# A change to a kernel

A Trainium2 kernel in raw Bass. Each change is traced through the code before it is run; then its result is given, and at the end why.

## The inputs

From the reference program:

~~~python
D_MODEL = 1024
BATCH = 1
SEQ = 128
DEPTH = 2
DEC_BATCH = 1
DEC_SEQ = 2048
PAST_LEN = 256
GRID_W = 64
N_MIXERS = 2
N_ATTN_LAYERS = (DEPTH + 1) // 2
N_MLSTM_LAYERS = DEPTH // 2
HEAD_DIM = 64
N_HEADS = D_MODEL // HEAD_DIM
N_KV_HEADS = N_HEADS // 4
GROUP = N_HEADS // N_KV_HEADS
WINDOW = 128
QBLK = 128
KWIN = QBLK + 2 * WINDOW
ROPE_BASE = 10000.0
ATTN_Q_DIM = N_HEADS * HEAD_DIM
ATTN_KV_DIM = N_KV_HEADS * HEAD_DIM
ATTN_IN_DIM = 2 * ATTN_Q_DIM + 2 * ATTN_KV_DIM
M_HEADS = 8
M_HD = D_MODEL // M_HEADS
M_DIM = M_HEADS * M_HD
M_CHUNK = 64
M_IN_DIM = 5 * M_DIM + 4 * M_HEADS
EPS = 1e-6
kernel_name = 'hybrid_dit_swa_mlstm_step'
_drawn_inputs = setup_inputs
def setup_inputs(seed: int = 0) -> dict:
    key = jax.random.key(seed)
    ks = jax.random.split(key, 24)
    def nrm(k, shape, s):
        return s * jax.random.normal(k, shape, dtype=jnp.float32)
    D = D_MODEL
    i_bias = nrm(ks[19], (N_MLSTM_LAYERS, 2, M_HEADS), 0.1)
    f_bias = 3.0 + nrm(ks[20], (N_MLSTM_LAYERS, 2, M_HEADS), 0.5)
    b_gates = jnp.stack([i_bias[:, 0], f_bias[:, 0], i_bias[:, 1], f_bias[:, 1]], axis=1).reshape(N_MLSTM_LAYERS, 4 * M_HEADS)
    return {
        'x_prompt': nrm(ks[0], (BATCH, SEQ, D), 1.0),
        'x_sample': nrm(ks[1], (DEC_BATCH, DEC_SEQ, D), 1.0),
        'cache_k': nrm(ks[2], (DEC_BATCH, N_ATTN_LAYERS, PAST_LEN, N_KV_HEADS, HEAD_DIM), 1.0),
        'cache_v': nrm(ks[3], (DEC_BATCH, N_ATTN_LAYERS, PAST_LEN, N_KV_HEADS, HEAD_DIM), 1.0),
        'state_C': nrm(ks[4], (DEC_BATCH, N_MLSTM_LAYERS, 2, M_HEADS, M_HD, M_HD), 0.5),
        'state_n': nrm(ks[5], (DEC_BATCH, N_MLSTM_LAYERS, 2, M_HEADS, M_HD), 0.5),
        'state_m': nrm(ks[6], (DEC_BATCH, N_MLSTM_LAYERS, 2, M_HEADS), 0.5),
        'c': nrm(ks[7], (DEC_BATCH, D), 1.0),
        'c_ctx': nrm(ks[8], (D,), 1.0),
        'attn_norm_w': 1.0 + nrm(ks[9], (N_ATTN_LAYERS, D), 0.02),
        'attn_ada_w': nrm(ks[10], (N_ATTN_LAYERS, D, 3 * D), 0.5 * D ** -0.5),
        'attn_ada_b': nrm(ks[11], (N_ATTN_LAYERS, 3 * D), 0.02),
        'attn_w_in': nrm(ks[12], (N_ATTN_LAYERS, D, ATTN_IN_DIM), D ** -0.5),
        'attn_sink': nrm(ks[13], (N_ATTN_LAYERS, N_HEADS), 0.5),
        'attn_w_out': nrm(ks[14], (N_ATTN_LAYERS, ATTN_Q_DIM, D), ATTN_Q_DIM ** -0.5),
        'mlstm_norm_w': 1.0 + nrm(ks[15], (N_MLSTM_LAYERS, D), 0.02),
        'mlstm_ada_w': nrm(ks[16], (N_MLSTM_LAYERS, D, 3 * D), 0.5 * D ** -0.5),
        'mlstm_ada_b': nrm(ks[17], (N_MLSTM_LAYERS, 3 * D), 0.02),
        'mlstm_w_in': nrm(ks[18], (N_MLSTM_LAYERS, D, M_IN_DIM), D ** -0.5),
        'mlstm_b_gates': b_gates,
        'mlstm_w_out': nrm(ks[21], (N_MLSTM_LAYERS, M_DIM, D), M_DIM ** -0.5),
        'final_norm_w': 1.0 + nrm(ks[22], (D,), 0.02),
    }
def setup_inputs(seed=0):
    import zlib
    import numpy as np
    out = dict(_drawn_inputs(seed))
    spreads = {}
    factors = {'state_m': 11.548,
     'attn_norm_w': 2.898,
     'attn_sink': 64.0,
     'final_norm_w': 21.443,
     'cache_k': 8.0,
     'cache_v': 8.0,
     'state_C': 3.294,
     'state_n': 3.922}
    for name, (base, spread) in spreads.items():
        noise = np.random.default_rng([zlib.crc32(name.encode()), seed]).standard_normal(out[name].shape)
        drawn = base * np.exp(spread * noise) if base else spread * noise
        out[name] = __import__('jax').numpy.asarray(drawn.astype(out[name].dtype))
    for name, factor in factors.items():
        out[name] = (out[name] * factor).astype(out[name].dtype)
    return out
~~~

## The kernel

This version passes the check below. Parts that the changes do not touch are left out, as marked.

~~~python
import math
from contextlib import ExitStack
import concourse.bass as bass
from concourse import mybir
F32 = mybir.dt.float32
F32R = mybir.dt.float32r
BF16 = mybir.dt.bfloat16
ALU = mybir.AluOpType
ACT = mybir.ActivationFunctionType
AX = mybir.AxisListType
ds = bass.ds
P = 128
D = 1024
KT = D // P
SAMPLE = 2048
NS = SAMPLE // P
CTX = NS
NT = NS + 1
T = NT * P
PAST = 256
HD = 64
# ... lines 22 to 29 left out
KLAT = PAST
# ... lines 31 to 61 left out
def settle(E, eng):
    eng.sem_inc(E.s_tick, 1)
def first_stage(E, s_first_lo):
    nc = E.nc
    tiles_only, gate_take, columns, late = (Shelf(nc, E.attn_where + x) for x in (0, 18432, 22528, 32000))
    sem = lambda n: E.semaphore(n)
# ... lines 68 to 70 left out
    s_exp, s_silu, s_sel, s_vec, s_vecs = (sem(x) for x in (
        "cond_exp", "cond_silu", "row_sum_selector", "vec_turned", "vec_copied"))
    s_ck, s_ckt, s_ckc, s_cko = (sem(x) for x in ("ck_loaded", "ck_turned", "ck_copied", "ck_stored"))
    s_ada = [sem(f"ada_loaded{j}") for j in range(6)]
    s_prod, s_row, s_gsum, s_grow, s_gst, s_turned, s_mod = (sem(x) for x in (
# ... lines 76 to 79 left out
    s_sq, s_std, s_rs, s_xn, s_tp, s_ha, s_hd, s_hi, s_lo = (sem(x) for x in (
# ... lines 81 to 85 left out
    htmp = [columns(f"htmp{j}", [P, KT, P]) for j in range(2)]
    pair = [E.arena[:, 3:7, :].rearrange("p a (b m) -> p (a b) m", m=512), late("ada1", [P, KT, 512])[:, :, :]]
    unborn = [t[:, :, x * P:(x + 4) * P] for t in (E.h_full, E.h_hi_full) for x in (8, 12)]
    ada = pair + unborn + [pair[j] for j in (0, 1, 0, 1, 1, 1)]
# ... lines 90 to 92 left out
    vecs = columns("vecs", [P, 48])
    sel = columns("sel", [P, 2])
    rows = [E.arena[:, 7, j * 512:(j + 1) * 512] for j in range(2)]
# ... lines 96 to 103 left out
    xb = own + unwritten + own + [spot] + own[0:2]
    ckt = E.h_hi_full[:, :, CTX * P:T].rearrange("p (h x) t -> p h x t", x=2)
    modps, vecps = [E.bank[0][:, 480 + j * 2 * KT:480 + (j + 1) * 2 * KT] for j in range(2)], E.bank[6]
    row_bank = lambda n: E.bank[2 + n % 2] if n < 4 else E.bank[2]
    hbank = [E.bank[4:6], E.bank[6:8]]
    x_src = lambda n: E.a["x_prompt"][0] if n == CTX else E.x_tile(n)
    cond_of = lambda n: 1 if n == CTX else 0
# ... lines 111 to 116 stand in the diff
                   8: [(1, 0, 0, 2)], 9: [(1, 0, 2, 7)], 10: [(1, 0, 7, 8), (1, 1, 0, 2)], 11: [(1, 1, 2, 6)],
                   12: [(1, 1, 6, 8)], 13: [(2, None, 0, 3)], 14: [(2, None, 3, 8)]}
    def load_chunk(sp, n):
        layer, c = n // 6, n % 6
# ... lines 121 to 127 stand in the diff
        sp.wait_ge(s_tp, n - 9 if n < 14 else n - 4)
        load_tile(sp, n)
    def load_bias(sp, layer):
        b = E.a["attn_ada_b"] if layer == 0 else E.a["mlstm_ada_b"]
        for r in range(2):
            sp.dma_start(gbias[layer][r:r + 1, :], b[:, 2 * D:3 * D]).then_inc(s_bias, 16)
    def sync(sp):
# ... lines 135 to 171 left out
    def load_mask(sp):
        sp.dma_start(E.wmask[:, :], E.a["window_mask"]).then_inc(s_wmask, 16)
    def sync_last(sp):
        sp.wait_ge(s_grow, 4)
        sp.dma_start(E.gates_dram[1], grow[1]).then_inc(s_gst, 16)
        sp.wait_ge(s_gst, 32)
# ... lines 178 to 183 stand in the diff
            pool.wait_ge(s_xn, min(n + 3, NT))
# ... lines 185 to 191 stand in the diff
                pool.tensor_copy(w_hi[:, :, :], raw[:, :, :]).then_inc(s_whi, 1)
    def scalar(act):
        with nc.allow_non_contiguous_dma(reason="short vectors"):
            act.dma_start(cnd[:, 0, :], E.a["c"].rearrange("a (p k) -> p (a k)", k=KT)).then_inc(s_cond, 16)
            act.dma_start(cnd[:, 1, :], E.a["c_ctx"].rearrange("(p k) -> p k", k=KT)).then_inc(s_cond, 16)
            act.dma_start(E.ident[:, :], E.a["ident"]).then_inc(s_ident, 16)
# ... lines 198 to 202 left out
        act.activation(cnd_e[:, :, :], cnd[:, :, :], ACT.Exp, scale=-1.0).then_inc(s_exp, 1)
        def stats(n):
# ... lines 205 to 207 left out
            act.activation(std[:, n:n + 1], ss[:, n:n + 1], ACT.Sqrt, bias=E.eps[:, 0:1], scale=1.0 / D).then_inc(s_std, 1)
        load_tile(act, 0)
        def copy_rows(n):
            act.wait_ge(s_prod, n + 1)
            if is_gate(n - 2):
                act.wait_ge(s_gsum, gate_no(n - 2) + 1)
            else:
                act.wait_ge(s_turned, turn_no(n - 2) + 1)
            act.copy(rows[n % 2][:, :], row_bank(n)[:, :]).then_inc(s_row, 1)
        def cached_keys(x):
# ... lines 218 to 236 stand in the diff
                copy_rows(CHUNK_BEHIND[n + 1])
            if n in (3, 4):
                cached_keys(n - 3)
        return copy_rows
    def vector(dve):
        dve.memset(silu[:, :, :], 0.0).then_inc(s_silu, 1)
# ... lines 243 to 245 left out
        dve.tensor_scalar(cnd_e[:, :, :], cnd_e[:, :, :], 1.0, None, ALU.add).then_inc(s_silu, 1)
# ... lines 247 to 249 left out
        dve.tensor_tensor(silu[:, :, 0:2].rearrange("p k c -> p c k"), cnd[:, :, :], cnd_e[:, :, :], ALU.mult).then_inc(s_silu, 1)
        dve.wait_ge(s_ident, 16)
        dve.tensor_reduce(sel[:, :], E.ident[:, :].rearrange("p (g r) -> p r g", g=4)[:, 0:2, :], AX.X, ALU.add).then_inc(s_sel, 1)
# ... lines 253 to 255 left out
        def scaled(n):
            reciprocal(n)
            dve.wait_ge(s_rs, n + 1)
            dve.tensor_scalar(xb[n], xb[n], rs[:, n:n + 1], None, ALU.mult).then_inc(s_xn, 1)
        def copy_rows(n):
            dve.wait_ge(s_prod, n + 1)
            if n >= 2:
                if is_gate(n - 2):
                    dve.wait_ge(s_gsum, gate_no(n - 2) + 1)
                else:
                    dve.wait_ge(s_turned, turn_no(n - 2) + 1)
            dve.tensor_copy(rows[n % 2][:, :], row_bank(n)[:, :]).then_inc(s_row, 1)
        def gate_row(n):
            layer = n // 6
            dve.wait_ge(s_gsum, gate_no(n) + 1)
# ... lines 271 to 315 stand in the diff
                scaled(n + 2)
            if n == 1:
                dve.wait_ge(s_whi, 1)
                dve.tensor_tensor(w_lo[:, :, :], raw[:, :, :], w_hi[:, :, :], ALU.subtract).then_inc(s_first_lo, 2)
            if n in (5, 8):
                gate_row(4 if n == 5 else 5)
        low_part(NT - 1)
        return copy_rows, gate_row, mods
    def turn_of(pe, n):
        layer, c = n // 6, n % 6
        pe.wait_ge(s_row, n + 1)
        if is_gate(n):
# ... lines 328 to 341 stand in the diff
                pe.wait_ge(s_grow, gate_no(n - 1) + 1)
# ... lines 343 to 348 stand in the diff
        ins.then_inc(s_prod, 1)
    def tensor(pe, first_keys):
        chunk, turn = (lambda n: chunk_of(pe, n)), (lambda n: turn_of(pe, n))
        def transposes(n):
            pe.wait_ge(s_xn, n + 1)
            if n >= 2:
                pe.wait_ge(s_ha, n - 1)
                pe.wait_ge(s_hd, n - 1)
            for k in range(KT):
                last = pe.transpose(hbank[n % 2][k // 4][:, (k % 4) * P:(k % 4 + 1) * P],
                                    xb[n][:, k * P:(k + 1) * P], E.ident[:, :])
            last.then_inc(s_tp, 1)
# ... lines 361 to 367 left out
        pe.wait_ge(s_vecs, 1)
# ... lines 369 to 376 left out
        for t in range(2, NT):
# ... lines 378 to 392 left out
            for g, part, k0, k1 in KEYS_BEHIND.get(t, ()):
                first_keys(g, k0, k1, part)
            if t in CHUNK_BEHIND:
                chunk(CHUNK_BEHIND[t])
    S = Env()
    S.sync, S.sync_ropes, S.sync_last, S.load_chunk, S.load_bias, S.load_mask = sync, sync_ropes, sync_last, load_chunk, load_bias, load_mask
    S.gpsimd, S.scalar, S.vector, S.tensor, S.chunk_of, S.turn_of = gpsimd, scalar, vector, tensor, chunk_of, turn_of
    S.s_prod = s_prod
    S.s_lo, S.s_ha, S.s_hd, S.s_mod, S.s_grow, S.s_gst = s_lo, s_ha, s_hd, s_mod, s_grow, s_gst
    return S
class Projection:
    def __init__(self, E, ctx, tag, blocks_per_iter, buffers=None):
        nc = E.nc
        self.E, self.B = E, blocks_per_iter
        sb = lambda n, s, d=F32: ctx.enter_context(nc.sbuf_tensor(f"{tag}_{n}", s, d))
        sem = lambda n: E.semaphore(f"{tag}_{n}")
# ... lines 409 to 411 left out
        self.s_hi = sem("w_hi_ready")
        self.s_lo = sem("w_lo_ready")
        self.s_used = sem("w_first_half_used")
        self.s_unit = sem("unit_done")
    def sp_load(self, sp, n, pieces):
        sp.wait_ge(self.s_lo, at(n * 2))
        settle(self.E, sp)
# ... lines 419 to 421 left out
    def pool_hi(self, pool, n, loads):
        pool.wait_ge(self.s_raw, at(loads * 16))
        for half in range(2):
# ... lines 425 to 428 left out
            settle(self.E, pool)
            k = slice(4 * half, 4 * half + 4)
            pool.tensor_copy(self.hi[:, k, :], self.raw[:, k, :]).then_inc(self.s_hi, 1)
    def act_hi(self, act, n, loads):
        act.wait_ge(self.s_raw, at(loads * 16))
        for half in range(2):
# ... lines 435 to 438 left out
            k = slice(4 * half, 4 * half + 4)
            act.copy(self.hi[:, k, :], self.raw[:, k, :]).then_inc(self.s_hi, 1)
    def dve_lo(self, dve, n, halves=(0, 1)):
        for half in halves:
            dve.wait_ge(self.s_hi, at(n * 2 + half + 1))
            k = slice(4 * half, 4 * half + 4)
            dve.tensor_tensor(self.lo[:, k, :], self.raw[:, k, :], self.hi[:, k, :],
                              ALU.subtract).then_inc(self.s_lo, 1)
    def pe_unit(self, pe, n, g, bank):
        self.pe_slices(pe, n, g, bank, 0, KT)
    def pe_slices(self, pe, n, g, bank, k0, k1, tiles=None):
        E = self.E
        first, end = GROUPS[g]
        t0, t1 = tiles or (first, end)
        tok = slice(t0 * P, t1 * P)
        out = bank[:, (t0 - first) * P:(t1 - first) * P]
        for k in range(k0, k1):
            if g == 0 and k % 4 == 0:
                pe.wait_ge(self.s_lo, at(n * 2 + k // 4 + 1))
            pe.matmul(out, self.lo[:, k, :], E.h_hi[:, k, tok], start=(k == 0), stop=False)
            pe.matmul(out, self.hi[:, k, :], E.h_lo[:, k, tok], start=False, stop=False)
            ins = pe.matmul(out, self.hi[:, k, :], E.h_hi[:, k, tok], start=False, stop=(k == KT - 1))
            if g == NG - 1 and k == 3:
                ins.then_inc(self.s_used, 1)
        if k1 == KT and t1 == end:
# ... lines 464 to 467 left out
def phase_attn(E):
    nc = E.nc
    SWAP = [(p + 16) % 32 for p in range(32)]
    with ExitStack() as ctx:
        sem = lambda n: E.semaphore(n)
        sb = Shelf(nc, E.attn_where)
        split = lambda name, at0, cols: nc.alloc_sbuf_tensor_at(name, [P, cols], F32R, offset=at0)
# ... lines 475 to 499 left out
        J = Projection(E, ctx, "attn", 5, E.first_w)
# ... lines 501 to 517 left out
        E.og_tile = lambda t, j: t[:, :, (NT - 1 - j) * P:(NT - j) * P]
        early_raw = [E.og_tile(E.h_full, n)[:, 0:KT - 1, :] for n in range(2)]
        early_hi, early_lo = ([E.og_tile(t, n) for n in range(2)] for t in (E.h_hi, E.h_lo))
        s_ogl, s_ohi, s_ewhi, s_eogl, s_ewlo = (sem(x) for x in (
            "early_og_loaded", "early_og_hi", "early_w_hi", "early_og_lo", "early_w_lo"))
        E.w_order = (1, 2, 0, 3, 4, 5, 6, 7)
# ... lines 524 to 539 left out
        PAIRED = 8
# ... lines 541 to 543 left out
        def turned_half(slot, half):
            if slot < PAIRED:
                return E.bank[4 + half][:, slot * HD:(slot + 1) * HD]
            at0 = (slot - PAIRED) * P + half * HD
            return E.bank[7][:, at0:at0 + HD]
# ... lines 549 to 556 left out
        def keys_part(i):
            if i == NG:
                return slice(0, PAST)
            t0, wl, wc = lat_ctx(i)
            return slice(KLAT + t0, KLAT + t0 + wl)
        queries_part = lambda i: slice(i * 512, i * 512 + 512)
# ... lines 563 to 574 left out
        E.count_from_one = count_from_one
        S = first_stage(E, J.s_lo)
        with nc.Block() as block:
            @block.sync
            def _(sp):
# ... lines 580 to 616 left out
                for kv in range(NKV):
# ... lines 618 to 622 left out
                    if kv == 0:
                        sp.wait_ge(S.s_gst, 16)
# ... lines 625 to 675 left out
            def _(pool):
                S.gpsimd(pool)
                pool.sem_inc(J.s_hi, 2)
                def head(kv, last):
                    rope = 0
                    for m, kind in enumerate(kinds):
                        if kind == "g":
                            sub = m // 2 - 1
                            bbase = kv * (2 * NT) + sub * NT
                            def sink_less_max(b):
# ... lines 686 to 688 left out
                                pool.tensor_tensor(sarg[:, b % 2, :], negm[:, b % 2, :],
                                                   sink[:, kv * 4 + 2 * sub:kv * 4 + 2 * sub + 2], ALU.add).then_inc(s_sarg, 1)
                            def scale(r):
# ... lines 692 to 696 left out
                                pool.tensor_tensor(g, g, shuf, ALU.mult).then_inc(s_scaled, 1)
# ... lines 698 to 722 left out
                        for g in range(NG):
# ... lines 724 to 733 left out
                            pool.tensor_tensor(o, o, turned, ALU.add).then_inc(s_rope, 1)
# ... lines 735 to 738 left out
            def _(act):
# ... lines 740 to 744 left out
                for kv in range(NKV):
# ... lines 746 to 761 left out
                    if kv == 0:
                        act.wait_ge(S.s_gst, 16)
# ... lines 764 to 774 left out
                    if kv == 0:
                        act.wait_ge(S.s_prod, 12)
# ... lines 777 to 787 left out
                    for sub in range(2):
# ... lines 789 to 805 left out
                        def exponential(b, hh):
# ... lines 807 to 810 left out
                            act.activation(x, x, ACT.Exp, bias=negm[:, b % 2, hh:hh + 1], scale=-1.0,
# ... lines 812 to 816 left out
                        def gate_tanh(g):
# ... lines 818 to 821 left out
                            act.activation(gth[g % 2][:, 0:w], unit_bank(kv, 2, g)[:, 0:w], ACT.Tanh, scale=0.5).then_inc(s_gth, 1)
# ... lines 823 to 847 left out
            def _(dve):
                copy_rows, gate_row, mods = S.vector(dve)
                dve.wait_ge(s_ready, 1)
                def rope_unit(kv, rope, m, rows, dst, off, req, g):
# ... lines 852 to 858 left out
                    settle(E, dve)
                    dve.stream_shuffle(shuf_of(kv, rope)[0:rows, 0:wl], bank[0:rows, 0:wl], SWAP).then_inc(s_shuf, 1)
                    dve.wait_ge(s_cs[b], at(kv * (16 * (8 - b)) + 16 * (rope // 2 + 1)))
                    ins = dve.tensor_tensor(dst[0:rows, off + t0:off + t0 + wl], bank[0:rows, 0:wl],
                                            cs[b][0:rows, 0, 0:wl], ALU.mult)
# ... lines 864 to 867 left out
                def head(kv, last):
# ... lines 869 to 871 left out
                    dve.tensor_scalar(nsk, sink[:, kv * 4:kv * 4 + 4].rearrange("p (a b) -> p a b", a=2), -1.0, None, ALU.mult).then_inc(s_nk, 1)
                    for m, kind in enumerate(kinds):
# ... lines 874 to 876 left out
                        def softmax_max(w):
# ... lines 878 to 883 left out
                            settle(E, dve)
# ... lines 885 to 887 left out
                            dve.tensor_tensor_reduce(x, y, window(b),
                                                     scale=-(HD ** -0.5), scalar=nsk[:, sub, hh:hh + 1],
                                                     op0=ALU.add, op1=ALU.min,
# ... lines 891 to 898 left out
                        def denominators(b):
# ... lines 900 to 902 left out
                            dve.tensor_tensor(den[:, p, :], rsum[:, p, :], esink[:, p, :], ALU.add).then_inc(s_den, 1)
# ... lines 904 to 910 left out
                        def gate(b):
# ... lines 912 to 917 left out
                            if b < LONE:
                                dve.scalar_tensor_tensor(g, weighted, 0.5, g, ALU.mult, ALU.mult).then_inc(s_og, 1)
                                return
                            dve.scalar_tensor_tensor(g, spread, 0.5, g, ALU.mult, ALU.mult).then_inc(s_gr, 1)
                            dve.wait_ge(s_gr, at((kv * 2 + sub) * (NT - LONE) + b - LONE + 1))
                            dve.tensor_tensor(g, weighted, g, ALU.mult).then_inc(s_og, 1)
                        def keys_low(i):
                            c = keys_part(i)
                            dve.wait_ge(s_khi, at(kv * (NG + 1) + i + 1))
                            dve.tensor_tensor(k_lo[:, c], kT[:, c], k_hi[:, c], ALU.subtract).then_inc(s_klo, 1)
                        def queries_low(i):
                            c = queries_part(i)
                            dve.wait_ge(s_qhi, at((kv * 2 + sub) * QPARTS + i + 1))
                            dve.tensor_tensor(q_lo[:, c], qT[:, c], q_hi[:, c], ALU.subtract).then_inc(s_qlo, 1)
                        def ungated(g):
# ... lines 933 to 935 left out
                            dve.scalar_tensor_tensor(gT[:, t0 * P:t1 * P], gth[g % 2][:, 0:w], 1.0, unit_bank(kv, m, g)[:, 0:w],
                                                     ALU.add, ALU.mult).then_inc(s_release, 1)
                        for g in range(NG):
                            t0, t1 = GROUPS[g]
                            w = (t1 - t0) * P
                            tok = slice(t0 * P, t1 * P)
# ... lines 942 to 945 left out
                            if kind == "kv":
# ... lines 947 to 956 left out
                                if kv == 0 and g == 1:
                                    mods(1)
# ... lines 959 to 978 left out
                            else:
# ... lines 980 to 985 left out
                                if g == 0 and m == 2:
                                    dve.wait_ge(s_vT, at(kv * 4 + 4))
                                    dve.wait_ge(s_nk, at(kv + 1))
                                    if kv == 0:
                                        dve.wait_ge(S.s_gst, 32)
# ... lines 991 to 999 left out
                        for s in range(1, NT + 3):
# ... lines 1001 to 1013 left out
                            if s in (11, NT - 1) and last and m == 4:
                                n = s // CTX
                                dve.wait_ge(s_ohi, at(n + 1))
                                dve.tensor_tensor(early_lo[n][:, 0:KT - 1, :], early_raw[n], early_hi[n][:, 0:KT - 1, :], ALU.subtract)
                                dve.tensor_tensor(early_lo[n][:, KT - 1, :], gT[:, n * P:(n + 1) * P], early_hi[n][:, KT - 1, :], ALU.subtract).then_inc(s_eogl, 1)
                            if s in (NT, NT + 1) and last and m == 4:
                                k, c = E.w_order[0], slice((s - NT) * 512, (s - NT) * 512 + 512)
                                dve.wait_ge(s_ewhi, at(1))
                                dve.tensor_tensor(E.w_low[:, k, c], spare[:, k, c], E.w_hi[:, k, c], ALU.subtract).then_inc(s_ewlo, 1)
                        if last and m == 4:
                            for i in range(1, 3):
                                k = E.w_order[i]
                                dve.wait_ge(s_ewhi, at(i + 1))
                                dve.tensor_tensor(E.w_low[:, k, :], spare[:, k, :], E.w_hi[:, k, :], ALU.subtract).then_inc(s_ewlo, 1)
                for kv in range(NKV):
                    head(kv, kv == NKV - 1)
            @block.tensor
            def _(pe):
                def unit(kv, m, g, k0=0, k1=KT):
                    sub = m // 2 - 1
                    if k0 > 0 or (kv, m) == (0, 0):
# ... lines 1035 to 1041 stand in the diff
                            pe.wait_ge(s_vS, at(kv * 3 + 3))
                        elif g == 0:
                            pe.wait_ge(s_pTA, at(kv * (2 * LONG) + LONG))
                            pe.wait_ge(s_pTB, at(kv * (2 * NT) + NT))
                        elif g == 2 and sub == 0:
                            pe.wait_ge(s_kvo, at(kv * 2 + 2))
                        elif g == 3:
# ... lines 1049 to 1055 left out
                    J.pe_slices(pe, kv * 5 + m, g, unit_bank(kv, m, g), k0, k1)
                def values_turned(kv):
# ... lines 1058 to 1061 left out
                    settle(E, pe)
# ... lines 1063 to 1070 left out
                def attend(kv, sub, after):
# ... lines 1072 to 1074 left out
                    def scores(b):
                        if b >= 1:
                            pe.wait_ge(s_nm, at(base + 2 * b))
                        rows = [slice(HD * hh, HD * hh + HD) for hh in range(2)]
# ... lines 1079 to 1084 left out
                        k0, k1 = KLAT + max(b - 1, 0) * P, KLAT + min(b + 2, NS) * P
                        t = slice(b * P, (b + 1) * P)
# ... lines 1087 to 1090 left out
                        for n, (x, y) in enumerate(parts):
                            for hh, r in enumerate(rows):
                                ins = pe.matmul(E.bank[2 * hh + 1][:, 0:k1 - k0], x[r, t], y[r, k0:k1],
# ... lines 1094 to 1096 left out
                    def turn(b):
# ... lines 1098 to 1103 left out
                        for i, pair in enumerate(zip(low, high)):
                            if i == PAIRED:
                                pe.wait_ge(s_upper, at((kv * 2 + sub) * LONG + long_before(b + 1)))
                            for half, (hh, t) in enumerate(pair):
                                r = slice(half * HD, half * HD + HD)
# ... lines 1109 to 1174 left out
                def first_keys(g, k0=0, k1=KT, part=None):
# ... lines 1176 to 1178 left out
                    if k0 == 0:
                        pe.wait_ge(s_ready, 1)
                        pe.wait_ge(S.s_lo, t1)
                    J.pe_slices(pe, 0, g, unit_bank(0, 0, g), k0, k1, (t0, t1))
                S.tensor(pe, first_keys)
                S.turn_of(pe, 8)
                S.chunk_of(pe, 9)
                pe.wait_ge(S.s_ha, NS)
                pe.wait_ge(S.s_hd, NS)
                first_keys(3)
                S.turn_of(pe, 9)
                first_keys(4)
                S.chunk_of(pe, 10)
                unit(0, 1, 0)
                S.turn_of(pe, 10)
# ... lines 1194 to 1197 left out
                S.chunk_of(pe, 11)
                unit(0, 1, 4)
                S.turn_of(pe, 11)
# ... lines 1201 to 1224 left out
def first_output(E, L, take):
    nc = E.nc
    sem = lambda n: E.semaphore(f"{n}_out0")
# ... lines 1228 to 1246 left out
    s_sq, s_std, s_rs, s_xn, s_tp, s_ha, s_hd, s_hi, s_lo = (sem(x) for x in (
# ... lines 1248 to 1253 left out
    og_hi, og_lo, og_raw = ([E.og_tile(t, j) for j in range(3)] for t in (E.h_hi, E.h_lo, E.h_full))
    modulated = lambda n, k0, k1: E.h_full[:, k0:k1, n * P:(n + 1) * P]
    ybank = [E.PS[:, 0:2, :], E.PS[:, 2:4, :]]
    hbank = [E.bank[4:6], E.bank[6:8]]
    halves = lambda t: t[:, :].rearrange("p (a n) -> p a n", a=2)
    cond_of = lambda n: 1 if n == CTX else 0
# ... lines 1260 to 1285 left out
    def gpsimd(pool):
# ... lines 1287 to 1293 left out
        def high(n):
            pool.wait_ge(s_ha, n + 1)
            pool.wait_ge(s_hd, n + 1)
            settle(E, pool)
            pool.tensor_copy(E.h_hi[:, :, n * P:(n + 1) * P], modulated(n, 0, KT)).then_inc(s_hi, 1)
        for n in range(NT):
# ... lines 1300 to 1302 left out
            pool.tensor_tensor(xb[n % 2][:, :], xb[n % 2][:, :], xn[n % 2][:, :], ALU.add).then_inc(s_x1, 1)
# ... lines 1304 to 1313 left out
    def scalar(act):
        def modulate(n):
            act.wait_ge(s_tp, n + 1)
            for k in range(4):
                last = act.activation(modulated(n, k, k + 1), hbank[n % 2][0][:, k * P:(k + 1) * P].unsqueeze(1), ACT.Identity,
                                      bias=E.hshift[:, 1, cond_of(n), k:k + 1],
                                      scale=E.hscale[:, 1, cond_of(n), k:k + 1])
            last.then_inc(s_ha, 1)
        def biased(g):
# ... lines 1323 to 1325 left out
            act.activation(L.nat[:, t0 * P:t1 * P], E.bank[GATE_BANK[g]][0:4 * MH, 0:(t1 - t0) * P], ACT.Identity,
                           bias=gbias[:, 0:1]).then_inc(s_nat, 1)
# ... lines 1328 to 1330 left out
        for n in range(NT):
# ... lines 1332 to 1342 left out
            act.activation(std[:, j:j + 1], ss[:, j:j + 1], ACT.Sqrt, bias=E.eps[:, 0:1], scale=1.0 / D).then_inc(s_std, 1)
# ... lines 1344 to 1348 left out
    def vector(dve):
        def og_low(n):
            dve.wait_ge(s_oghi, n + 1 - EARLY_OG)
            dve.tensor_tensor(og_lo[n % 3], og_raw[n % 3], og_hi[n % 3], ALU.subtract).then_inc(s_oglo, 1)
        def modulate(n):
            dve.wait_ge(s_tp, n + 1)
            for k in range(4, KT):
                last = dve.tensor_scalar(modulated(n, k, k + 1), hbank[n % 2][1][:, (k - 4) * P:(k - 3) * P].unsqueeze(1),
                                         E.hscale[:, 1, cond_of(n), k:k + 1],
                                         E.hshift[:, 1, cond_of(n), k:k + 1], ALU.mult, ALU.add)
            last.then_inc(s_hd, 1)
        def low(n):
            dve.wait_ge(s_hi, n + 1)
            dve.tensor_tensor(E.h_lo[:, :, n * P:(n + 1) * P], modulated(n, 0, KT),
                              E.h_hi[:, :, n * P:(n + 1) * P], ALU.subtract).then_inc(s_lo, 1)
        for k in range(EARLY_W, KT):
            dve.wait_ge(s_whi, k - EARLY_W + 1)
            dve.tensor_tensor(w_lo[:, k, :], raw[:, k, :], w_hi[:, k, :], ALU.subtract).then_inc(s_wlo, 1)
        dve.wait_ge(s_gwhi, 1)
        dve.tensor_tensor(gw_lo[:, 0:GW], gw_raw, gw_hi[:, 0:GW], ALU.subtract).then_inc(s_gwlo, 1)
        dve.wait_ge(s_gwlo, 1)
        og_low(2)
        def gated(n):
# ... lines 1372 to 1374 left out
            if n >= 2:
                dve.wait_ge(s_tp, n - 1)
            dve.tensor_tensor(halves(xn[j]), ybank[j], halves(gbc), ALU.mult).then_inc(s_t, 1)
        for n in range(NT):
# ... lines 1379 to 1393 left out
            dve.tensor_scalar(xn[j][:, :], xb[j][:, :], rs[:, j:j + 1], None, ALU.mult).then_inc(s_xn, 1)
# ... lines 1395 to 1401 left out
    def tensor(pe):
# ... lines 1403 to 1425 left out
        def transposes(n):
            pe.wait_ge(s_xn, n + 1)
            if n >= 2:
                pe.wait_ge(s_ha, n - 1)
                pe.wait_ge(s_hd, n - 1)
# ... lines 1431 to 1433 left out
            last.then_inc(s_tp, 1)
# ... lines 1435 to 1440 left out
        def gate_unit(g):
# ... lines 1442 to 1449 left out
            if g == 4:
                pe.wait_ge(s_ha, NS)
                pe.wait_ge(s_hd, NS)
            pe.wait_ge(s_lo, t1)
# ... lines 1454 to 1463 left out
        pe.wait_ge(s_ha, NT)
        pe.wait_ge(s_hd, NT)
    O = Env()
    O.sync, O.gpsimd, O.scalar, O.vector, O.tensor = sync, gpsimd, scalar, vector, tensor
    O.s_y, O.s_nat, O.s_flat, O.s_chunks, O.s_consts, O.s_m0, O.s_causal, O.s_rows, O.s_st, O.s_ha, O.s_hd = (
        s_y, s_nat, s_flat, s_chunks, s_consts, s_m0, s_causal, s_rows, s_st, s_ha, s_hd)
# ... lines 1470 to 1474 left out
class GateTiles:
    def __init__(self, E, nat, shelf):
        self.E = E
        tile = lambda name, shape: shelf(f"gt_{name}", shape)
        sem = lambda n: E.semaphore(f"gt_{n}")
# ... lines 1480 to 1485 left out
        self.entry, self.last, self.nlast = (tile(n, [P, 8]) for n in ("entry", "last", "nlast"))
# ... lines 1487 to 1492 left out
        (self.s_rev, self.s_mag, self.s_exp, self.s_ln, self.s_step, self.s_U, self.s_R, self.s_rows, self.s_entry,
         self.s_cols, self.s_last, self.s_M, self.s_dd, self.s_dec, self.s_em, self.s_mout,
         self.s_cM, self.s_cem, self.s_ctx, self.s_w0, self.s_wk, self.s_EM, self.s_turned, self.s_done) = (sem(n) for n in (
# ... lines 1496 to 1506 left out
    def act_exp(self, act):
        for n, t in enumerate((self.lf, self.lfc)):
            act.wait_ge(self.s_mag, n + 1)
            act.activation(t[:, :], t[:, :], ACT.Exp, scale=-1.0).then_inc(self.s_exp, 1)
    def act_log(self, act):
        for n, t in enumerate((self.lf, self.lfc)):
            act.wait_ge(self.s_exp, n + 1)
            act.activation(t[:, :], t[:, :], ACT.Ln, bias=self.E.one[0:t.shape[0], 0:1]).then_inc(self.s_ln, 1)
    def act_context(self, act):
        act.wait_ge(self.s_cM, 1)
        act.activation(self.MWc[:, 2:4, :], self.MWc[:, 0:2, :], ACT.Exp, scale=-1.0).then_inc(self.s_ctx, 1)
# ... lines 1518 to 1521 left out
        act.activation(self.EMc[:, :], self.EMc[:, :], ACT.Exp, scale=-1.0).then_inc(self.s_wk, 1)
    def act_weights(self, act):
# ... lines 1524 to 1529 left out
        act.activation(self.EM[:, :], self.EM[:, :], ACT.Exp, scale=-1.0).then_inc(self.s_EM, 1)
# ... lines 1531 to 1535 left out
    def dve(self, dve, s_consts, s_m0, J):
        E = self.E
# ... lines 1538 to 1547 left out
        for n, (rows, G, lf, b, U, R) in enumerate(sets):
# ... lines 1549 to 1552 left out
        for rows, G, lf, b, U, R in sets:
# ... lines 1554 to 1556 left out
        for rows, G, lf, b, U, R in sets:
            dve.tensor_tensor(pair(U), part(G, 0), pair(b), ALU.subtract).then_inc(self.s_U, 1)
        for n, (rows, G, lf, b, U, R) in enumerate(sets):
            dve.wait_ge(self.s_U, n + 1)
            dve.tensor_tensor_scan(R[:, 0:P], self.zeros[0:rows, :], U[:, 0:P], -BIG, ALU.add, ALU.max).then_inc(self.s_R, 1)
            dve.tensor_tensor_scan(backward(R, rows), self.zeros[0:rows, :], backward(U, rows), -BIG, ALU.add, ALU.max).then_inc(self.s_R, 1)
# ... lines 1563 to 1566 left out
        dve.tensor_tensor(self.m_out[:, :], self.bc[:, ends], self.nlastc[:, 0:2], ALU.subtract).then_inc(self.s_mout, 1)
        dve.tensor_tensor(pair(self.EMc), pair(self.bc), pair_of(self.MWc), ALU.add).then_inc(self.s_cem, 1)
# ... lines 1569 to 1572 left out
        rows = E.bank[2][0:1, :].rearrange("p (x y c) -> p x y c", x=2, c=NS)
# ... lines 1574 to 1586 left out
        dve.tensor_tensor(heads(self.dec_row), self.O[:, :, 1:NS + 1], heads(self.last_row), ALU.subtract).then_inc(self.s_dd, 1)
# ... lines 1588 to 1594 left out
        dve.tensor_scalar(self.nlast[:, 0:2], self.last[:, 0:2], -1.0, None, ALU.mult).then_inc(self.s_last, 2)
        dve.tensor_tensor(pair(self.EM), pair(self.b), self.MW[:, 0:2, :], ALU.add).then_inc(self.s_em, 1)
# ... lines 1597 to 1601 left out
        dve.wait_ge(self.s_turned, 2)
# ... lines 1603 to 1606 left out
        dve.wait_ge(self.s_turned, 3)
        columns(WK_COL, 6)
        dve.tensor_copy(E.decay[:, :, :, :], E.bank[6][:, 2 * P:4 * P].rearrange("p (d h c) -> p d h c", d=2, c=NS)).then_inc(self.s_done, 1)
        dve.wait_ge(self.s_turned, 4)
        columns(EM_COL, 4)
    def pe_rows(self, pe):
        E = self.E
        pe.wait_ge(self.s_rev, 1)
        pe.wait_ge(self.s_R, 2)
        for x, t in enumerate((self.R, self.b)):
            for d, order in ((0, E.ident[:, :]), (1, self.rev[:, :])):
                at0 = x * 2 * P + d * P
# ... lines 1619 to 1624 left out
    def pe_entry(self, pe):
        E = self.E
# ... lines 1627 to 1631 left out
        ins.then_inc(self.s_turned, 1)
        self.turn(pe, 4, self.U).then_inc(self.s_turned, 1)
# ... lines 1634 to 1638 left out
    def pe_columns(self, pe):
        E = self.E
# ... lines 1641 to 1643 left out
        pe.matmul(E.bank[6][:, 2 * P:4 * P], self.ones[0:1, :], self.dec_row[:, :, :, :].rearrange("p d h c -> p (d h c)"),
                  start=True, stop=True).then_inc(self.s_turned, 1)
        pe.wait_ge(self.s_EM, 1)
        pe.wait_ge(self.s_done, 2)
        self.turn(pe, 4, self.EM).then_inc(self.s_turned, 1)
def pair_of(t):
    return t[:, 0:2, :]
class FinalOutput:
    def __init__(self, E):
        self.E = E
        sem = lambda n: E.semaphore(f"{n}_out1")
# ... lines 1655 to 1680 left out
    def load_og(self, sp, n, k0, k1):
        with self.E.nc.allow_non_contiguous_dma(reason="512-byte rows"):
            sp.dma_start(self.og_raw[n % 3][:, k0:k1, :], self.E.ogT_dram[k0:k1, :, n * P:(n + 1) * P].rearrange("k p t -> p k t")).then_inc(self.s_og[n % 3], 16)
# ... lines 1684 to 1691 left out
        E = self.E
# ... lines 1693 to 1709 left out
    def pool(self, pool):
        for n in range(1, 3):
            self.og_high(pool, n)
        for n in range(NT - 1):
# ... lines 1714 to 1716 left out
            pool.tensor_tensor(self.xb[n % 3], self.xb[n % 3], self.scaled[n % 2], ALU.add).then_inc(self.s_x1, 1)
# ... lines 1718 to 1734 left out
    def dve_first_og(self, dve, gT):
# ... lines 1736 to 1738 left out
        dve.tensor_tensor(lo[:, KT - 1, :], gT[:, 0:P], hi[:, KT - 1, :], ALU.subtract).then_inc(self.s_oglo, 1)
    def act(self, act):
        E = self.E
        for i in range(self.EARLY_W, 2 * KT):
            self.w_high(act, i)
        for n in range(NT):
# ... lines 1745 to 1752 left out
            act.activation(self.std[:, j:j + 1], self.ss[:, j:j + 1], ACT.Sqrt, bias=E.eps[:, 0:1], scale=1.0 / D).then_inc(self.s_std, 1)
            act.wait_ge(self.s_xn, n + 1)
            act.dma_start(E.out_prompt if n == CTX else E.out_sample[n * P:(n + 1) * P, :], self.y[j]).then_inc(self.s_st[j], 16)
    def dve(self, dve):
        E = self.E
        halves = lambda t: t.rearrange("p (a n) -> p a n", a=2)
        def og_low(n):
            dve.wait_ge(self.s_oghi, n)
            dve.tensor_tensor(self.og_lo[n % 3], self.og_raw[n % 3], self.og_hi[n % 3],
                              ALU.subtract).then_inc(self.s_oglo, 1)
# ... lines 1763 to 1790 left out
        E = self.E
# ... lines 1792 to 1821 left out
def phase_mlstm(E):
# ... lines 1823 to 1825 left out
    with ExitStack() as ctx:
        fixed = Shelf(nc, E.where)
        sb = lambda n, s, d=F32: fixed(f"m_{n}", s, d)
        sem = lambda n: E.semaphore(f"m_{n}")
        E.causal = sb("causal", [P, 2, P])
        E.cols = sb("gate_columns", [P, MH, NT, 3, 2])
        E.decay = sb("decay_factors", [P, 2, MH, NS])
# ... lines 1833 to 1851 left out
        J = Projection(E, ctx, "mlstm", 5, weights)
# ... lines 1853 to 1885 left out
        E.count_from_one = count_from_one
# ... lines 1887 to 1891 left out
        with nc.Block() as block:
# ... lines 1893 to 2015 left out
            def _(act):
# ... lines 2017 to 2043 left out
                def head(h, last):
# ... lines 2045 to 2090 left out
                    for s in range(STEPS):
# ... lines 2092 to 2108 left out
                        if 0 <= c < NT:
                            act.wait_ge(s_rec, at(h * NT + c + 1))
                            act.wait_ge(s_hT, at(h * NT + max(c - 2, 0)))
                            act.activation(hm[c % 3][:, :], num_bank(c)[:, 0:MHD], ACT.Copy,
                                           scale=rec[c % 2][:, 0:1]).then_inc(s_part, 1)
# ... lines 2114 to 2121 left out
            def _(dve):
# ... lines 2123 to 2128 left out
                def head(h, last):
# ... lines 2130 to 2132 left out
                    def weighted_scores(s):
# ... lines 2134 to 2136 left out
                        S = E.bank[s % 2][:, 0:P].unsqueeze(1).to_broadcast([P, 2, P])
# ... lines 2138 to 2337 left out
def build(nc, a, outs):
    E = Env()
    E.nc, E.a = nc, a
    (E.out_prompt, E.out_sample, new_k, new_v, E.new_C, E.new_n, E.new_m) = outs
    E.out_prompt = E.out_prompt[0]
    E.out_sample = E.out_sample[0]
    E.new_k = new_k[0, 0].rearrange("s h d -> s (h d)")
    E.new_v = new_v[0, 0].rearrange("s h d -> s (h d)")
    E.cache_v = a["cache_v"][0, 0].rearrange("(t p) h d -> p t (h d)", p=P)
    E.x_tile = lambda n: a["x_sample"][0, ds(n * P, P), :] if not isinstance(n, int) else a["x_sample"][0, n * P:(n + 1) * P, :]
    dram = lambda n, s: nc.dram_tensor(n, s, F32, kind="Internal").ap()
    E.gates_dram = dram("gate_rows", [2, 2, D])
    E.ckt_dram = dram("cached_keys_turned", [P, NKV * PAST])
    E.recip_dram = dram("reciprocals_by_token", [2 * NKV, 3, 2, 4 * P])
    E.ogT_dram = dram("gated_output", [KT, P, T])
    E.x1_dram = dram("layer0_output", [T, D])
    E.gate_dram = dram("gates_by_token", [4 * MH, SAMPLE])
    E.gate_ctx_dram = dram("gates_by_token_ctx", [4 * MH, P])
    E.rows_lat = dram("gate_rows_mlstm", [MH * NS, 4, P])
    E.rows_ctx = dram("gate_rows_mlstm_ctx", [MH, 4, P])
    with ExitStack() as ctx:
        sb = lambda n, s, d=F32: ctx.enter_context(nc.sbuf_tensor(n, s, d))
        E.s_tick = ctx.enter_context(nc.semaphore("tick"))
        E.s_kept = ctx.enter_context(nc.semaphore("last_attention_output_stored"))
# ... lines 2362 to 2365 left out
        E.semaphore = semaphore
        E.from_one = lambda: list(phase_semaphores)
# ... lines 2368 to 2371 left out
        E.start_at_one = start_at_one
# ... lines 2373 to 2378 left out
        E.PS = ctx.enter_context(nc.psum_tensor("psum", [P, 8, 512], F32))
        E.bank = [E.PS[:, b, :] for b in range(8)]
        E.ident = sb("ident", [P, P])
        E.eps = sb("eps", [P, 1])
        E.one = sb("one", [P, 1])
        E.hscale = sb("hscale", [P, 2, 2, KT])
        E.hshift = sb("hshift", [P, 2, 2, KT])
        with ExitStack() as c1:
            where = nc.sbuf_base
            E.h_hi = c1.enter_context(nc.sbuf_tensor("h_hi", [P, KT, T], F32R))
            E.h_hi_full = place("h_hi_full", [P, KT, T], F32, where)
            where = nc.sbuf_base
            E.h_lo = c1.enter_context(nc.sbuf_tensor("h_lo", [P, KT, T], F32R))
# ... lines 2392 to 2442 left out
~~~

## The check

Each version is built for the chip and then run in the instruction-level simulator with its race detector on. The run must end, and the outputs must be finite and agree with the reference within bounds. A version can fail by a data race, a semaphore race, a deadlock, NaN or inf, wrong values, a read of memory that it has not written, or a refusal by the build. The simulator fills memory that was never written with NaN and refuses most reads of bytes that still belong to an earlier tile. The race detector takes semaphore waits and drains, with what follows from them, as order. Queue order serves between TensorE's matmuls and transposes, except in the row-tile case below; on another engine it does not order a compute instruction's write after an earlier compute instruction's read, whatever the distance. It also counts as data races, when nothing orders them, two engines on one PSUM bank and 32-partition quadrant, reads included; two matmuls from different row tiles of one tiling mode into one bank and quadrant; and two Pool instructions in which different Q7 cores both read or both write the same 16 partitions, the cores being counted from each operand's start partition. A wait on an engine's compute instruction covers its earlier compute instructions. Most reads of SBUF or PSUM bytes last written under another tensor's name are refused, padding included.

## Change 1, to the kernel above

~~~diff
--- before.py
+++ after.py
@@ -111,6 +111,8 @@
     is_gate = lambda n: n % 6 >= 4
     gate_no = lambda n: 2 * (n // 6) + n % 6 - 4
     turn_no = lambda n: 4 * (n // 6) + n % 6
+    COLUMNS = (0, 2, 1, 3, 4, 5)
+    s_fourth, s_hi0 = (sem(x) for x in ("fourth_piece_first_half", "first_tile_half_hi"))
     AHEAD = 3
     CHUNK_BEHIND = {5: 4, 8: 5, 10: 6, 12: 7, 15: 8}
     KEYS_BEHIND = {4: [(0, 0, 0, 3)], 5: [(0, 0, 3, 5)], 6: [(0, 0, 5, 8), (0, 1, 0, 2)], 7: [(0, 1, 2, 8)],
@@ -121,7 +123,13 @@
         w = E.a["attn_ada_w"] if layer == 0 else E.a["mlstm_ada_w"]
         if used_by[n] is not None:
             sp.wait_ge(s_prod, used_by[n] + 1)
-        sp.dma_start(ada[n], w[0].rearrange("(p k) m -> p k m", k=KT)[:, :, c * 512:(c + 1) * 512]).then_inc(s_ada[n % 6], 16)
+        x = COLUMNS[c]
+        piece = w[0].rearrange("(p k) m -> p k m", k=KT)[:, :, x * 512:(x + 1) * 512]
+        if n == 3:
+            sp.dma_start(ada[n][:, 0:4, :], piece[:, 0:4, :]).then_inc(s_fourth, 16)
+            sp.dma_start(ada[n][:, 4:KT, :], piece[:, 4:KT, :]).then_inc(s_ada[n], 16)
+            return
+        sp.dma_start(ada[n], piece).then_inc(s_ada[n % 6], 16)
     def load_tile(eng, n):
         eng.dma_start(xb[n], x_src(n)).then_inc(s_x[n % NX], 16)
     def load_next(sp, n):
@@ -178,6 +186,9 @@
         sp.wait_ge(s_wmask, 16)
     def gpsimd(pool):
         E.count_from_one(pool)
+        pool.wait_ge(s_hd, 1)
+        settle(E, pool)
+        pool.tensor_copy(E.h_hi[:, 0:4, 0:P], htmp[0][:, 0:4, :]).then_inc(s_hi0, 1)
         for n in range(NT):
             pool.wait_ge(s_ha, n + 1)
             pool.wait_ge(s_hd, n + 1)
@@ -185,7 +196,8 @@
             if n == CTX:
                 pool.wait_ge(s_cko, 16)
             settle(E, pool)
-            pool.tensor_copy(E.h_hi[:, :, n * P:(n + 1) * P], htmp[n % 2][:, :, :]).then_inc(s_hi, 1)
+            k = slice(0 if n else 4, KT)
+            pool.tensor_copy(E.h_hi[:, k, n * P:(n + 1) * P], htmp[n % 2][:, k, :]).then_inc(s_hi, 1)
             if n == 0:
                 pool.wait_ge(s_raw, 32)
                 settle(E, pool)
@@ -218,19 +230,21 @@
             act.wait_ge(s_ckt, x + 1)
             act.copy(ckt[:, :, x, :], E.bank[3][:, :].rearrange("p (h t) -> p h t", h=NKV)).then_inc(s_ckc, 1)
         act.wait_ge(s_silu, 2)
+        def modulate(n, ks):
+            c = cond_of(n)
+            for k in ks:
+                last = act.activation(htmp[n % 2][:, k, :], hbank[n % 2][k // 4][:, (k % 4) * P:(k % 4 + 1) * P], ACT.Identity,
+                                      bias=E.hshift[:, 0, c, k:k + 1], scale=E.hscale[:, 0, c, k:k + 1])
+            return last
         stats(0)
         stats(1)
         stats(2)
-        act.wait_ge(s_mod, 1)
+        act.wait_ge(s_mod, 2)
         for n in range(NT):
             act.wait_ge(s_tp, n + 1)
             if n >= 2:
                 act.wait_ge(s_lo, n - 1)
-            c = cond_of(n)
-            for k in range(4):
-                last = act.activation(htmp[n % 2][:, k, :], hbank[n % 2][0][:, k * P:(k + 1) * P], ACT.Identity,
-                                      bias=E.hshift[:, 0, c, k:k + 1], scale=E.hscale[:, 0, c, k:k + 1])
-            last.then_inc(s_ha, 1)
+            modulate(n, range(4) if n else range(4, KT)).then_inc(s_ha, 1)
             if n + AHEAD < NT:
                 stats(n + AHEAD)
             if n + 1 in CHUNK_BEHIND:
@@ -271,45 +285,52 @@
             dve.wait_ge(s_bias, 32 * (layer + 1))
             cols = slice((n % 6 - 4) * 512, (n % 6 - 3) * 512)
             dve.tensor_tensor(grow[layer][:, cols], row_bank(n)[0:2, :], gbias[layer][:, cols], ALU.add).then_inc(s_grow, 1)
-        def mods(layer):
-            dve.wait_ge(s_turned, 4 * layer + 4)
+        def mods(layer, k0=0, k1=KT):
+            dve.wait_ge(s_turned, 4 * layer + k1 // 2)
             v0 = layer * 24
             for c in range(2):
-                column = lambda b: modps[b].rearrange("p (k r) -> p k r", r=2)[:, :, c]
-                dve.tensor_tensor(E.hshift[:, layer, c, :], column(0), vecs[:, v0 + 8:v0 + 16], ALU.add)
-                ins = dve.tensor_tensor(E.hscale[:, layer, c, :], column(1), vecs[:, v0 + 16:v0 + 24], ALU.add)
+                column = lambda b: modps[b].rearrange("p (k r) -> p k r", r=2)[:, k0:k1, c]
+                dve.tensor_tensor(E.hshift[:, layer, c, k0:k1], column(0), vecs[:, v0 + 8 + k0:v0 + 8 + k1], ALU.add)
+                ins = dve.tensor_tensor(E.hscale[:, layer, c, k0:k1], column(1), vecs[:, v0 + 16 + k0:v0 + 16 + k1], ALU.add)
             ins.then_inc(s_vecs, 1)
-            dve.wait_ge(s_vecs, 2 + layer)
+            dve.wait_ge(s_vecs, 1 + layer + k1 // 4)
             for c in range(2):
-                ins = dve.scalar_tensor_tensor(E.hscale[:, layer, c, :], E.hscale[:, layer, c, :], 1.0,
-                                               vecs[:, v0:v0 + 8], ALU.add, ALU.mult)
+                ins = dve.scalar_tensor_tensor(E.hscale[:, layer, c, k0:k1], E.hscale[:, layer, c, k0:k1], 1.0,
+                                               vecs[:, v0 + k0:v0 + k1], ALU.add, ALU.mult)
             ins.then_inc(s_mod, 1)
-        def modulate(n):
+        def modulate(n, ks=range(4, KT)):
             dve.wait_ge(s_tp, n + 1)
             if n >= 2:
                 dve.wait_ge(s_lo, n - 1)
             c = cond_of(n)
-            for k in range(4, KT):
-                last = dve.tensor_scalar(htmp[n % 2][:, k, :], hbank[n % 2][1][:, (k - 4) * P:(k - 3) * P],
+            for k in ks:
+                last = dve.tensor_scalar(htmp[n % 2][:, k, :], hbank[n % 2][k // 4][:, (k % 4) * P:(k % 4 + 1) * P],
                                          E.hscale[:, 0, c, k:k + 1], E.hshift[:, 0, c, k:k + 1], ALU.mult, ALU.add)
             last.then_inc(s_hd, 1)
         def low_part(n):
             dve.wait_ge(s_hi, n + 1)
-            dve.tensor_tensor(E.h_lo[:, :, n * P:(n + 1) * P], htmp[n % 2][:, :, :],
-                              E.h_hi[:, :, n * P:(n + 1) * P], ALU.subtract).then_inc(s_lo, 1)
+            k = slice(0 if n else 4, KT)
+            dve.tensor_tensor(E.h_lo[:, k, n * P:(n + 1) * P], htmp[n % 2][:, k, :],
+                              E.h_hi[:, k, n * P:(n + 1) * P], ALU.subtract).then_inc(s_lo, 1)
         dve.wait_ge(s_vec, 1)
         dve.tensor_copy(vecs[:, :], vecps[:, 0:48]).then_inc(s_vecs, 1)
         copy_rows(0)
         scaled(0)
         copy_rows(1)
+        dve.wait_ge(s_vecs, 1)
+        mods(0, 0, 4)
+        dve.wait_ge(s_mod, 1)
+        modulate(0, range(4))
         copy_rows(2)
+        dve.wait_ge(s_hi0, 1)
+        dve.tensor_tensor(E.h_lo[:, 0:4, 0:P], htmp[0][:, 0:4, :], E.h_hi[:, 0:4, 0:P], ALU.subtract)
         copy_rows(3)
         scaled(1)
-        dve.wait_ge(s_vecs, 1)
-        mods(0)
-        dve.wait_ge(s_mod, 1)
+        mods(0, 4, KT)
+        dve.wait_ge(s_mod, 2)
         for n in range(NT):
-            modulate(n)
+            if n:
+                modulate(n)
             if n >= 1:
                 low_part(n - 1)
             if n + 2 < NT:
@@ -328,14 +349,18 @@
             pe.matmul(row_bank(n)[0:2, :], sel[:, :], rows[n % 2][:, :], start=True, stop=True).then_inc(s_gsum, 1)
             return
         if layer == 1:
-            pe.wait_ge(s_mod, 1)
+            pe.wait_ge(s_mod, 2)
+        x = COLUMNS[c]
         for b in range(4):
-            at0 = ((c % 2) * 4 + b) * 2
-            ins = pe.matmul(modps[c // 2][:, at0:at0 + 2], rows[n % 2][:, b * P:(b + 1) * P], sel[:, :],
+            at0 = ((x % 2) * 4 + b) * 2
+            ins = pe.matmul(modps[x // 2][:, at0:at0 + 2], rows[n % 2][:, b * P:(b + 1) * P], sel[:, :],
                             start=True, stop=True)
         ins.then_inc(s_turned, 1)
     def chunk_of(pe, n):
-        pe.wait_ge(s_ada[n % 6], 16 * (n // 6 + 1))
+        if n == 3:
+            pe.wait_ge(s_fourth, 16)
+        else:
+            pe.wait_ge(s_ada[n % 6], 16 * (n // 6 + 1))
         if n >= 5:
             pe.wait_ge(s_row, n)
             if is_gate(n - 1):
@@ -343,6 +368,8 @@
         elif n >= 2:
             pe.wait_ge(s_row, n - 1)
         for k in range(KT):
+            if n == 3 and k == 4:
+                pe.wait_ge(s_ada[n], 16)
             q = k % 4
             ins = pe.matmul(row_bank(n)[32 * q:32 * q + 32, :], silu[:, k, :], ada[n][:, k, :],
                             start=(k < 4), stop=(k >= 4))
@@ -1035,7 +1062,7 @@
                         pass
                     elif (kv, m) == (0, 1):
                         if g == 2:
-                            pe.wait_ge(S.s_mod, 2)
+                            pe.wait_ge(S.s_mod, 3)
                         pe.wait_ge(s_release, at((1, 2, 3, NG, NG + 1)[g]))
                     elif kinds[m] == "g":
                         if g == 0 and sub == 0:
~~~

### Trace

1. Hunks in order.
 - `COLUMNS = (0, 2, 1, 3, 4, 5)`, and new semaphores `s_fourth`, `s_hi0`.
 - `load_chunk`: piece `c` now loads column block `COLUMNS[c]`; chunk 3 becomes two DMAs, on `s_fourth` and `s_ada[3]`.
 - `gpsimd`: new early copy of `htmp[0][:, 0:4]` to `h_hi[:, 0:4, 0:P]`; tile 0 in the loop does only 4:8.
 - `scalar`: `modulate` helper; waits `s_mod` 2; tile 0 takes k 4..7.
 - `vector`: `mods` by halves, tile 0 modulated (k 0..3) before `copy_rows(2)`, half of `h_lo` early.
 - `turn_of`: `x` picks the `modps` columns; the layer 1 wait becomes `s_mod` 2.
 - `chunk_of`: chunk 3 waits twice.
 - `unit`: `S.s_mod` wait 3 in place of 2.

2. Column mapping. Chunk 0 loads block 0 (shift, k 0..3), chunk 1 block 2 (scale, k 0..3), chunk 2 block 1 (shift, k 4..7), chunk 3 block 3. `turn_of` with x = 2 gives `modps[1]`, at0 = 0, 2, 4, 6; x = 1 gives `modps[0]`, at0 = 8 to 14. `column(b)` views 16 columns as (k r), so k 0..3 are columns 0..7, filled by turns 0 and 1. Gate blocks 4 and 5 stay put. Layer 1 uses the same permutation in load and turn. Mapping correct.

3. Counters. `s_turned`: `4 * layer + k1 // 2` is 2 for the first half, 4 for the second, 8 for layer 1. `s_vecs`: copy 1, first half 2, second 3, layer 1 4; the waits `1 + layer + k1 // 4` are 2, 3, 4. `s_mod`: 1, 2, then 3 for `mods(1)`; ACT and layer 1 turns wait 2, the projection waits 3. `s_hd`: once in the early call and once for each n = 1..16, so 17 as before. `s_ha` 17, `s_hi` 17, `s_lo` 17; the early low half raises nothing. All agree.

4. Bank 0 collision? `mods(0, 0, 4)` has DVE reading bank 0 after `s_turned` 2. Turn 2 writes bank 0 columns 488 to 495, same quadrants. Turn 2 begins with `pe.wait_ge(s_row, n + 1)`, that is 3, raised by DVE's `copy_rows(2)`, which now follows `mods(0, 0, 4)`. The wait covers DVE's earlier instructions, so the reads are ordered before the write. The second half reads after `s_turned` 4; the next printed bank 0 turn is chunk 6, behind `s_mod` 2. Each turn is a single matmul with `start=True`; the Trainium skill's PSUM page says that clears bits and not data, so earlier columns stay readable.

5. Banks 4 and 5 for tile 0. DVE reads `hbank[0][0]` = bank 4, ACT with k 4..7 reads `hbank[0][1]` = bank 5: different banks. Both follow `s_tp` 1. `transposes(2)` rewrites them only after `s_ha` 1 and `s_hd` 1, now raised by these swapped readers. Tile 1 uses banks 6 and 7 with the old split. No collision between ACT and DVE.

6. Affine operands. DVE's early `modulate` waits `s_mod` 1, after both condition columns of k 0..3 are written. ACT waits 2 before k 4..7. The in-place scale update waits `s_vecs` for its own producer. `hshift` is written earlier on DVE than the waited instruction, hence covered. The vec slices, such as `v0 + 16 + k0 : v0 + 16 + k1`, are width 4 like the `modps` view.

7. `htmp[0]` and the split. DVE writes 0:4, `s_hd` 1, Pool copies, `s_hi0` 1, DVE subtracts. The subtraction therefore sees its own earlier write through Pool's wait. Pool's loop for n = 0 waits `s_ha` 1 and copies 4:8, then `s_hi` 1, then `low_part(0)` writes `h_lo` 4:8 and raises `s_lo`. Does a first-half reader of `h_lo` see an uncompleted write? `s_lo` 1 follows both DVE subtractions, and a wait on the later covers the earlier. For n = 2, ACT writes `htmp[0][:, 0:4]` after `s_lo` 1, which covers the Pool reads (through `s_hi0` and `s_hi`) and DVE's reads. DVE's own rewrite of 4:8 at n = 2 also waits `s_lo` 1. Middle trip n = 8 and last n = 16 take the old paths with full slices.

8. Early write of `h_hi` tile 0. The loop copy is preceded by `pool.wait_ge(s_xn, min(n + 3, NT))`; the new copy has no such wait. Is 3 needed as a buffer guard? It says that `scaled(2)` is done, yet PE still reads `xb[2]` after scaling, so it is no guard for that buffer. `s_ha` 1 formerly also covered ACT's `stats(1)` and `stats(2)`; their scratch output (lines 205 to 207) is left out, as are the `xb` placements. `stats(3)` is issued after ACT raises `s_ha`, so a fixed scratch in tile 0 would already have raced with the old copy. `unborn` pieces begin at column 8P, clear of tile 0. Nothing printed conflicts.

9. Split load. Chunk 3 is `ada[3]` = `h_full` columns 12P to 16P. Both DMAs write disjoint k halves and each has its own completion count. PE waits `s_fourth` 16, does k 0..3, waits `s_ada[3]` 16, then does k 4..7. Each k goes to quadrant `32 * q`, opened at k < 4 and closed at k >= 4, so the pause leaves open groups that nothing else clears. Chunk 9 waits `s_ada[3]` 32: the first 16 come from the second half and the rest from chunk 9's own DMA, whose `used_by` wait, by the buffer list, is for chunk 7. Those increments do not mix.

10. Deadlock by the new DVE order? DVE: rows 0, `scaled(0)`, rows 1, mods (needs turns 0 and 1), `modulate(0, range(4))` (needs `transposes(0)`), rows 2, wait `s_hi0`, rows 3, `scaled(1)`, mods (turns 2 and 3). PE must therefore issue turn 1 and `transposes(0)` before turn 2, since turn 2 needs `s_row` 3. Turn 1 needs only `s_row` 2; chunks 2 and 3 need `s_row` 1 and 2. The position of `transposes(0)` is in lines 361 to 376, left out. `scaled(0)` sits right after `copy_rows(0)`, so its data are available early; an order with `transposes(0)` behind turn 2 would hang, but no printed line shows one.

11. Rest of the cycle. `s_hi0` needs Pool, whose first wait after `count_from_one` is `s_hd` 1, already raised. Pool's tile 0 loop waits `s_ha` 1 (ACT after `s_mod` 2) and `s_xn` 3; DVE at n = 0 skips `modulate` and reaches `scaled(2)` before `low_part(0)` at n = 1. `transposes(1)` needs `s_xn` 2, raised before the second mods. No closed cycle here.

12. Legality. Pool touches only SBUF; the new Pool copy starts at partition 0, like its neighbours, so each core keeps its partitions. DVE `tensor_scalar` from PSUM and ACT Identity merely trade banks. Two new semaphores are added through `E.semaphore`; its total is left out.

13. Weighing. The counters, banks and halves all close on printed lines. The riskiest new access is DVE's read of bank 0 with turn 2 next, closed by `s_row` 3 behind `copy_rows(2)`. The remaining doubt is the unseen place of `transposes(0)`, where a hang would be the first failure. The forecast is a pass.

Verdict before the run: it passes the check (chance of passing: 76 in 100).

### Result

The version passed the check. It also gave the right result on a Trainium2 chip.

## Why change 1 passed

A near version failed with a data race:

~~~text
PsumBankConflict: PSUM bank conflict (core 0): DVE READ(psum) and the earlier Activation READ(psum) both use PSUM bank 4, partitions 0-31, and nothing orders them: the earlier instruction is Activation instruction #13 and engine DVE is only synchronized with Activation instructions through #11.
Prior Instruction I-1891 : ACT Activation out=[dt.float32@htmp0_80_set+128:[[1024, 128], [1, 128]]] in=[dt.float32@psum_set+2176:[[4096, 128], [1, 128]], dt.float32@hshift_set+1:[[32, 128], [1, 1]], dt.float32@hscale_set+1:[[32, 128], [1, 1]], 0] func=ActivationFunctionType.Identity  update:S[first_tile_half_act]++1
[cut]
~~~

From that version to this one:

~~~diff
--- before.py
+++ after.py
@@ -113,6 +113,5 @@
     turn_no = lambda n: 4 * (n // 6) + n % 6
     COLUMNS = (0, 2, 1, 3, 4, 5)
-    s_fourth, s_ha0, s_hd0, s_hi0 = (sem(x) for x in (
-        "fourth_piece_first_half", "first_tile_half_act", "first_tile_half_dve", "first_tile_half_hi"))
+    s_fourth, s_hi0 = (sem(x) for x in ("fourth_piece_first_half", "first_tile_half_hi"))
     AHEAD = 3
     CHUNK_BEHIND = {5: 4, 8: 5, 10: 6, 12: 7, 15: 8}
@@ -188,6 +187,5 @@
     def gpsimd(pool):
         E.count_from_one(pool)
-        pool.wait_ge(s_ha0, 1)
-        pool.wait_ge(s_hd0, 1)
+        pool.wait_ge(s_hd, 1)
         settle(E, pool)
         pool.tensor_copy(E.h_hi[:, 0:4, 0:P], htmp[0][:, 0:4, :]).then_inc(s_hi0, 1)
@@ -240,7 +238,4 @@
             return last
         stats(0)
-        act.wait_ge(s_tp, 1)
-        act.wait_ge(s_mod, 1)
-        modulate(0, (0, 1)).then_inc(s_ha0, 1)
         stats(1)
         stats(2)
@@ -250,5 +245,5 @@
             if n >= 2:
                 act.wait_ge(s_lo, n - 1)
-            modulate(n, range(4) if n else (4, 5)).then_inc(s_ha, 1)
+            modulate(n, range(4) if n else range(4, KT)).then_inc(s_ha, 1)
             if n + AHEAD < NT:
                 stats(n + AHEAD)
@@ -312,5 +307,5 @@
                 last = dve.tensor_scalar(htmp[n % 2][:, k, :], hbank[n % 2][k // 4][:, (k % 4) * P:(k % 4 + 1) * P],
                                          E.hscale[:, 0, c, k:k + 1], E.hshift[:, 0, c, k:k + 1], ALU.mult, ALU.add)
-            last.then_inc(s_hd if ks[-1] == KT - 1 else s_hd0, 1)
+            last.then_inc(s_hd, 1)
         def low_part(n):
             dve.wait_ge(s_hi, n + 1)
@@ -326,5 +321,5 @@
         mods(0, 0, 4)
         dve.wait_ge(s_mod, 1)
-        modulate(0, (2, 3))
+        modulate(0, range(4))
         copy_rows(2)
         dve.wait_ge(s_hi0, 1)
@@ -335,5 +330,6 @@
         dve.wait_ge(s_mod, 2)
         for n in range(NT):
-            modulate(n, range(4, KT) if n else (6, 7))
+            if n:
+                modulate(n)
             if n >= 1:
                 low_part(n - 1)
~~~

The weak spot is tile 0's first half, now computed before the second half's scale and shift exist. Transposes of tile 0 fill `hbank[0]`: bank 4 holds k 0..3 and bank 5 holds k 4..7.

The passing version gives each bank one reader. `modulate(0, range(4))` puts all of bank 4 on DVE. `modulate(n, range(4) if n else range(4, KT))` puts all of bank 5 on ACT, and `if n:` keeps DVE's loop from reading tile 0's banks. `transposes(2)` waits `s_ha` 1 and `s_hd` 1 before rewriting either bank, and tile 2's readers wait `s_tp` 3, so the later swap of engines is ordered too.

The near version split bank 4 itself: ACT ran `modulate(0, (0, 1))` and DVE `modulate(0, (2, 3))`, with no wait between them. The message names that pair's bank and the ACT instruction: its input offset 2176 is 4·512 + 128, so k = 1, and it updates `first_tile_half_act`. The DVE partner is likely k = 2, the first of its two. Bank 5 was split likewise, (4, 5) against (6, 7); no run shows that pair.

The deciding rule is the check's: two engines on one PSUM bank and quadrant, reads included. The Trainium skill's PSUM page measures ScalarE-read against VectorE-read as a real `PSUM_COLLISION`.

The trace in hindsight. The forecast was right. Step 5 decided it: it gives bank 4 to DVE and bank 5 to ACT and ties `transposes(2)` to `s_ha` 1 and `s_hd` 1. One sentence of step 4 is false: a turn that writes `modps` is not a single matmul but four, from `for b in range(4):`, each with `start=True`. Its conclusion stands, since each clears bits and not data. Step 13 ranked the bank 0 read as riskiest, while the near run broke on the bank 4 split that step 5 had closed. Step 10 rested on the left-out place of `transposes(0)`; the completed run settles that no hang follows from it. Step 8's doubt over left-out scratch and `xb` placement, step 9's over the left-out `used_by`, and step 12's over the semaphore total are also settled for this version by the clean run.

To carry over. When elementwise work on a matmul or transpose output is divided between ScalarE and VectorE, check that concurrent shares fall in different PSUM banks or quadrants; disjoint columns of one bank, even only read, still collide.
